# Two-block transformer trunk with spatial gating, attention and routed top-two experts

A Trainium2 kernel in raw Bass, and a series of changes to it. Each change is traced through the code, then its result is given.

The kernel runs 256 tokens of width 1024 through an even block (gated spatial mixing, a chunked recurrent mixer and a dense FFN) and an odd block (attention and a top-two expert layer). Weights arrive in pieces in a ring; ScalarE writes the high part of each piece, Vector subtracts to get the low part, and PE forms each product from three matmuls into one of eight PSUM banks. Norms, activations and evacuations are shared between ScalarE and Vector, and the Pool engine masks tiles. Each engine has its own program, and counting semaphores such as `lo_done`, `piece_used`, `act_evac` and `prep_done` order them. The expert layer gathers up to 128 tokens per item by a selection matmul, runs the FFN on them and scatters the result back into `h`, with extra items when an expert has more than 128 tokens.

## The inputs

The reference program's inputs, by name, type and shape:

~~~text
x: float32 [1, 256, 1024]
e_norm1: float32 [1, 1024]
e_w_in: float32 [1, 1024, 3080]
e_sgu_ln_g: float32 [1, 512]
e_sgu_ln_b: float32 [1, 512]
e_sgu_w: float32 [1, 8, 128, 128]
e_sgu_b: float32 [1, 8, 128]
e_conv_w: float32 [1, 4, 1536]
e_a_log: float32 [1, 4]
e_dt_bias: float32 [1, 4]
e_o_norm: float32 [1, 128]
e_w_out: float32 [1, 1024, 1024]
e_norm2: float32 [1, 1024]
e_ffn_w1: float32 [1, 1024, 2816]
e_ffn_w3: float32 [1, 1024, 2816]
e_ffn_w2: float32 [1, 2816, 1024]
o_norm1: float32 [1, 1024]
o_w_qkv: float32 [1, 1024, 3072]
o_w_out: float32 [1, 1024, 1024]
o_norm2: float32 [1, 1024]
o_router: float32 [1, 1024, 8]
o_moe_w1: float32 [1, 8, 1024, 2816]
o_moe_w3: float32 [1, 8, 1024, 2816]
o_moe_w2: float32 [1, 8, 2816, 1024]
final_norm: float32 [1024]
~~~

## The kernel

This version passes the check below. Parts that the changes do not touch are left out, as marked.

~~~python
import math
from contextlib import ExitStack
import concourse.bass as bass
from concourse import mybir
F32 = mybir.dt.float32
F32R = mybir.dt.float32r
I32 = mybir.dt.int32
ALU = mybir.AluOpType
ACT = mybir.ActivationFunctionType
AX = mybir.AxisListType
P = 128
EPS = 1e-6
EXP_LN = "natural_log_exp_and_others"
def trunk(nc, x, e_norm1, e_w_in, e_sgu_ln_g, e_sgu_ln_b, e_sgu_w, e_sgu_b, e_conv_w, e_a_log,
          e_dt_bias, e_o_norm, e_w_out, e_norm2, e_ffn_w1, e_ffn_w3, e_ffn_w2, o_norm1, o_w_qkv,
          o_w_out, o_norm2, o_router, o_moe_w1, o_moe_w3, o_moe_w2, final_norm, out):
    SEQ, D = x.shape[1], x.shape[2]
    TILES, DC = SEQ // P, D // P
    SGU_W = e_sgu_ln_g.shape[1]
    G = e_sgu_w.shape[1]
    GD = SGU_W // G
    H = e_a_log.shape[1]
    DK = e_o_norm.shape[1]
    KCONV = e_conv_w.shape[1]
    CONV_C = e_conv_w.shape[2] // P
    CH = 64
    NCH = SEQ // CH
    U = H * TILES
    SB_H, SB_D = 16, 64
    FF = e_ffn_w1.shape[2]
    FC = FF // P
    NE = o_router.shape[2]
    CW = 256
    SLOTS = P
    NB = SEQ // SLOTS
    NK = NB * NE
    assert TILES == 2 and DC == 8 and DK == P and U == 8 and FC == 22
    LEVELS = 6
    assert 2 ** LEVELS == CH
    QKV0, GATE0, BA0 = 2 * SGU_W, 2 * SGU_W + CONV_C * P, e_w_in.shape[2] - 2 * H
    R_EVEN, RING, SPLITS = 5, 11, 3
    N_IN, N_OUT, N_QKV = 12, D // CW, 3 * D // CW
    N_QK = 2 * D // CW
    FG = FF // CW
    PER = 3 * FG
    A_OUT, A_FFN = N_IN, N_IN + N_OUT
    A_QKV = A_FFN + PER
    A_WO = A_QKV + N_QKV
    A_MOE = A_WO + N_OUT
    assert PER % RING == 0 and PER % SPLITS == 0 and FG == 11
    HC = DC // 2
    def at_up(g, half):
        return (3 * g - 1 if g else 0) + half
    def at_down(g):
        return 3 * g + 4 if g < FG - 1 else PER - 1
    ITEM = {at_up(g, half): ("up", g, half) for g in range(FG) for half in range(2)}
    ITEM.update({at_down(g): ("down", g, 0) for g in range(FG)})
    assert sorted(ITEM) == list(range(PER))
    ALL_PARTS, HEAD, REST = range(PER), range(2), range(2, PER)
    SCAT_BANKS = (6, 7, 2, 6)
    OUT_BANKS = (0, 1, 4, 5)
    def slot_of(i):
        return i % R_EVEN if i < A_FFN else (i - A_FFN) % RING
    slots = [slot_of(i) for i in range(A_MOE + PER + SPLITS)]
    def before_it(i):
        same = [m for m in range(i) if slots[m] == slots[i]]
        return same[-1] if same else None
    def arrivals(i):
        return 32 * sum(slots[m] == slots[i] for m in range(i + 1))
    PER_SLOT = 32 * PER // RING
# ... lines 71 to 79 left out
    with ExitStack() as ctx:
        def sb(name, shape, dt=F32, stack=ctx):
            return stack.enter_context(nc.sbuf_tensor(name, shape, dt))
        def sem(name):
            return ctx.enter_context(nc.semaphore(name))
        PIECE = DC * CW
# ... lines 86 to 148 left out
        NZ = 384
# ... lines 150 to 177 left out
        ps = ctx.enter_context(nc.psum_tensor("ps", [P, 8, 512], F32))
        def two(b):
            return ps[:, b:b + 2, :].rearrange("p b n -> p (b n)")
# ... lines 181 to 227 left out
        def used(eng, i, n=None):
            eng.wait_ge(piece_used, i + 1 if n is None else n * PER + (i + 1))
        def count(n, per, c):
            return c if n is None else n * per + c
        def product(pe, o, a_hi, a_lo, b_hi, b_lo, first, last):
            pe.matmul(o, a_hi, b_hi, start=first, stop=False)
            pe.matmul(o, a_hi, b_lo, start=False, stop=False)
            return pe.matmul(o, a_lo, b_hi, start=False, stop=last)
# ... lines 236 to 302 left out
            def after(ins):
                own[0] += 1
                ins.then_inc(pool_own, 1)
                pool.wait_ge(pool_own, own[0])
            def keep(t, pattern, base, cm, op=ALU.is_ge, fill=0.0):
                after(pool.affine_select(out=t, in_=t, pattern=pattern, compare_op=op, fill=fill, base=base,
                                         channel_multiplier=cm))
# ... lines 310 to 367 left out
            def diag(t):
                return t[:, 0:2 * P].rearrange("p (a n) -> p a n", a=2)
            def mask_sp(i):
                pool.wait_ge(sp_ready, i + 1)
                pool.tensor_tensor(diag(sp_m[:, i % 2]), diag(sp_m[:, i % 2]), mask2, ALU.mult).then_inc(spm_ready, 1)
            def mask_att(i):
                pool.wait_ge(att_exp, i + 1)
                pool.tensor_tensor(diag(att[:, i % 2]), diag(att[:, i % 2]), mask2, ALU.mult).then_inc(att_ready, 1)
# ... lines 376 to 383 left out
        def _(act):
            own = [0]
            def after(ins):
                own[0] += 1
                ins.then_inc(act_own, 1)
                act.wait_ge(act_own, own[0])
            def norm(k, transposed=True, between=None):
                for t in range(TILES):
                    if k:
                        act.wait_ge(h_ready, TILES * (k - 1) + t + 1)
                    else:
                        act.wait_ge(ld_x[t], 16)
                    after(act.activation(xn[:, t, :], h[:, t, :], ACT.Square, accum_out=stat[:, k, t:t + 1]))
                    after(act.activation(stat[:, k, 2 + t:3 + t], stat[:, k, t:t + 1], ACT.Ln, scale=1.0 / D, bias=eps_col))
                    act.activation(stat[:, k, 4 + t:5 + t], stat[:, k, 2 + t:3 + t], ACT.Exp, scale=-0.5).then_inc(rinv_ready, 1)
                if between is not None:
                    between()
                if transposed:
                    for b in range(4):
                        act.wait_ge(xnT_done, 4 * k + b + 1)
                        act.activation(x_hi[:, 2 * b:2 * b + 2, :], ps[:, b, :].rearrange("p (c n) -> p c n", c=2),
                                       ACT.Copy).then_inc(xh_ready, 1)
            def split_hi(i, n=None):
                if n is None:
                    act.wait_ge(ring_in[slots[i]], arrivals(i))
                    if i >= SPLITS:
                        used(act, i - SPLITS)
                else:
                    act.wait_ge(ring_in[slots[i]], n * PER_SLOT + arrivals(i))
                    used(act, i - SPLITS, n)
                act.activation(w_hi[i % SPLITS][:, :], ring[slots[i]][:, :], ACT.Copy).then_inc(hi_done, 1)
            act.wait_ge(vec_own, 1)
            act.preload_act_table_set(EXP_LN)
            norm(0, between=lambda: split_hi(0))
            split_hi(1)
            act.wait_ge(ld_ba, 16)
            act.activation(ba_hi[:, :, :], w_ba[:, :, :], ACT.Copy).then_inc(bah_ready, 1)
            split_hi(2)
            act.wait_ge(ba_sb, 1)
            act.activation(small[:, 1], ba[:, :, 0:H], ACT.Exp, scale=-1.0).then_inc(gb_act, 1)
            act.wait_ge(ld_small, 32)
            act.activation(small[:, 2, 0, :], small[:, 0, 1, :], ACT.Exp).then_inc(gb_act, 1)
            act.wait_ge(gb_vec, 1)
            after(act.activation(small[:, 5], small[:, 4], ACT.Exp, scale=-1.0))
            act.activation(small[:, 6], small[:, 5], ACT.Ln, bias=one_col).then_inc(gb_act, 1)
            act.preload_act_table(ACT.Silu)
            def copy_conv(i):
# ... lines 431 to 436 left out
                for m in range(2):
                    c = (KCONV - 1) * CONV_C + 2 * i + m
                    ins = act.activation(qkvT[:, 2 * i + m, :], ps[:, i % 4, m * SEQ:(m + 1) * SEQ], ACT.Copy,
                                         scale=colt[:, c:c + 1])
                ins.then_inc(act_evac, 1)
            def silu_conv(i):
                act.wait_ge(conv_done, i + 1)
                act.activation(qkvT[:, 2 * i:2 * i + 2, :], qkvT[:, 2 * i:2 * i + 2, :], ACT.Silu).then_inc(silu_even, 1)
            flat_row = exp_row[:, :, :, :].rearrange("p h t n -> p (h t n)")
            for i in range(6):
# ... lines 447 to 453 left out
                if i == 4:
                    act.wait_ge(silu_even, 4)
                    act.activation(rn[:, :, :], qkvT[:, 0:2 * H, :], ACT.Square).then_inc(sq_ready, 1)
            silu_conv(5)
            act.preload_act_table_set(EXP_LN)
# ... lines 459 to 468 left out
            def evac_gate(i):
                used(act, i)
                act.activation(yT[:, 4 + 2 * (i - 6):6 + 2 * (i - 6), :], ps[:, i - 2, :].rearrange("p (c n) -> p c n", c=2),
                               ACT.Copy).then_inc(act_evac, 1)
                split_hi(i + SPLITS)
            evac_gate(6)
# ... lines 475 to 491 left out
            for i in (8, 9):
                used(act, i)
                act.activation(v_nat[:, :, (i - 8) * CW:(i - 7) * CW], ps[:, 4 + i % 2, :].rearrange("p (t n) -> p t n", t=TILES),
                               ACT.Gelu_apprx_tanh).then_inc(act_evac, 1)
                split_hi(i + SPLITS)
            for i in (10, 11):
                used(act, i)
                act.activation(yT[:, 2 * (i - 10):2 + 2 * (i - 10), :], ps[:, 4 + i % 2, :].rearrange("p (c n) -> p c n", c=2),
                               ACT.Gelu_apprx_tanh).then_inc(act_evac, 1)
                split_hi(i + SPLITS)
            act.preload_act_table(ACT.Silu)
            act.wait_ge(act_evac, 8)
            act.activation(yT[:, 4:8, :], yT[:, 4:8, :], ACT.Silu).then_inc(gate_ready, 1)
            act.preload_act_table_set(EXP_LN)
# ... lines 506 to 528 left out
            def ffn(tiles, first, unit0, group0, ahead, n=None, parts=ALL_PARTS, extra={}):
                def silu(g):
                    used(act, first + at_up(g, 1), n)
                    for t in range(tiles):
                        bank = 4 + (tiles * g + t) % (tiles + 1)
                        if tiles * g + t >= 1 or n is not None:
                            act.wait_ge(act_ready, count(n, FG, unit0 + tiles * (g - 1) + t + 1))
                        act.activation(silu_s[:, t, :], ps[:, bank, 0:CW], ACT.Silu).then_inc(silu_done, 1)
                def turned(g):
                    act.wait_ge(hT_done, count(n, FG, group0 + g + 1))
                    if g >= 2:
                        used(act, first + at_down(g - 2), n)
                    act.activation(hT_hi[:, g % 2, :, 0:tiles * P], ps[:, 7 if tiles == 2 else 3, 0:2 * tiles * P].rearrange(
                        "p (j n) -> p j n", j=2), ACT.Copy).then_inc(hTh_ready, 1)
                for p in parts:
                    kind, g, half = ITEM[p]
                    if kind == "up" and half == 1:
                        silu(g)
                    if kind == "up" and half == 0 and g >= 1:
                        turned(g - 1)
                    if p == PER - 2:
                        turned(FG - 1)
                    if p in extra:
                        extra[p]()
                    if p + SPLITS < PER + ahead:
                        split_hi(first + p + SPLITS, n)
            act.preload_act_table(ACT.Silu)
            ffn(TILES, A_FFN, 0, 0, SPLITS - 1)
            act.preload_act_table_set(EXP_LN)
            norm(2, between=lambda: split_hi(A_QKV + SPLITS - 1))
            for i in range(N_QK):
                used(act, A_QKV + i)
                src = ps[:, i % 4, :].rearrange("p (c n) -> p c n", c=2)
                if i < 4:
                    ins = act.activation(qT[:, 2 * i:2 * i + 2, :], src, ACT.Copy, scale=float(SB_D) ** -0.5)
                else:
                    ins = act.activation(kT[:, 2 * i - 8:2 * i - 6, :], src, ACT.Copy)
                ins.then_inc(act_evac, 1)
                split_hi(A_QKV + i + SPLITS)
            def log_part(i):
# ... lines 569 to 579 left out
            def evac_v(j):
                used(act, A_QKV + N_QK + j)
                act.activation(v_att[:, :, j * CW:(j + 1) * CW], ps[:, 2, :].rearrange("p (t n) -> p t n", t=TILES),
                               ACT.Copy).then_inc(act_evac, 1)
                split_hi(A_QKV + N_QK + j + SPLITS)
            def head_hi(pr):
                act.wait_ge(oh_done, 2 * pr + 2)
                if pr == 0:
                    used(act, A_WO - 1)
                act.activation(x_hi[:, pr, :], ps[:, 6 + pr % 2, 0:SEQ], ACT.Copy).then_inc(oh_hi, 1)
            for i in range(SB_H + 2):
                if i < SB_H:
# ... lines 592 to 603 left out
            norm(3)
            split_hi(A_MOE + 2)
            act.wait_ge(r_d, 1)
            act.activation(r_small[:, 1], r_small[:, 0], ACT.Exp).then_inc(r_exp, 1)
            act.preload_act_table(ACT.Silu)
            def evac_y(n):
                used(act, A_MOE + PER - 1, n)
                act.activation(y_exp[:, 512:D], ps[0:SLOTS, 1, :], ACT.Copy).then_inc(y_act, 1)
            def evac_xg(k):
                for b in range(2):
                    act.wait_ge(gather_done, k * 2 + (b + 1))
                    act.activation(x_hi[:, 4 * b:4 * b + 4, 0:SLOTS], ps[:, 6 + b, :].rearrange("p (c n) -> p c n", c=4),
                                   ACT.Copy).then_inc(xgh_ready, 1)
            def expert(n, ahead, parts):
                def before_end():
                    if ahead:
                        evac_xg(n + 1)
                    evac_y(n)
                ffn(1, A_MOE, TILES * FG, FG, ahead, n, parts, {PER - 1: before_end})
            evac_xg(0)
# ... lines 624 to 627 left out
            expert(NE - 1, 0, REST)
            act.wait_ge(items_ready, 1)
            n_more = act.value_load(item_i[0:1, 0, 0:1], min_val=0, max_val=7)
            with act.If(n_more > 0):
# ... lines 632 to 639 left out
        def _(pe):
# ... lines 641 to 652 left out
            def x_part(k, c):
                if k is not None and c % 2 == 0:
                    pe.wait_ge(xl_ready, 4 * k + c // 2 + 1)
            def piece(i, **dims):
                pe.wait_ge(lo_done, i + 1)
                return [w[i % SPLITS][:, :].rearrange("p (c n) -> p c n", c=DC) for w in (w_hi, w_lo)]
            def project_T(i, bank, parts=range(2), fresh=None):
                hi, lo = piece(i)
                for m in parts:
                    ms = slice(m * P, (m + 1) * P)
                    for c in range(DC):
                        x_part(fresh, c)
                        last = product(pe, ps[:, bank, m * SEQ:(m + 1) * SEQ], hi[:, c, ms], lo[:, c, ms], x_hi[:, c, :],
                                       x_lo[:, c, :], c == 0, c == DC - 1)
                if m == 1:
                    last.then_inc(piece_used, 1)
            def project_N(i, bank, parts=range(TILES)):
                hi, lo = piece(i)
                for t in parts:
# ... lines 672 to 683 left out
            def narrow_turn(bank, zT):
                n = zT.shape[0]
                for t in range(TILES):
                    last = pe.transpose(ps[:, bank, t * n:(t + 1) * n], zT[:, t * P:(t + 1) * P], ident[0:n, 0:n])
                return last
# ... lines 689 to 693 left out
            pe.wait_ge(bal_ready, 1)
            narrow(7, ba_hi, ba_lo).then_inc(ba_done, 1)
            def decay_rows():
                pe.wait_ge(consts_ready, 1)
# ... lines 698 to 706 left out
            def beta_rows():
                pe.wait_ge(gc_sb, 1)
                for u in range(U):
                    last = mm(two(6)[:, u * P:(u + 1) * P], small[:, 3, u % TILES, u // TILES:u // TILES + 1].to_broadcast([P, P]),
                              ident[:, :], start=True, stop=True)
                last.then_inc(row_done, 1)
            for i in range(1, 6):
                if i >= 4:
                    pe.wait_ge(act_evac, i - 3)
                if i == 1:
                    project_T(1, 1, [0])
                    pe.wait_ge(baT_ready, 1)
                    narrow_turn(7, ba_T).then_inc(ba_done, 1)
                    project_T(1, 1, [1])
                else:
                    project_T(i, i % 4)
                if i == 1:
                    pe.wait_ge(ld_ws, 32)
                    for g in range(G):
                        last = pe.transpose(two(4)[:, g * P:(g + 1) * P], ws_raw[:, g, :], ident[:, :])
                    last.then_inc(wsT_done, 1)
                if i == 2:
                    decay_rows()
                if i == 4:
                    beta_rows()
            pe.wait_ge(sq_ready, 1)
            pe.wait_ge(act_evac, 6)
            for b in (2, 3, 0, 1):
                last = mm(ps[:, b, :], ones[:, :], rn[:, 2 * b:2 * b + 2, :].rearrange("p a b -> p (a b)"), start=True, stop=True)
# ... lines 736 to 741 left out
            for m, src in enumerate((kbT, qkvT)):
# ... lines 743 to 747 left out
                last.then_inc(kk_done, 1)
            pe.wait_ge(act_evac, 8)
            pe.wait_ge(silu_even, 6)
            for m in range(2):
# ... lines 752 to 756 left out
            def gate_mix():
                pe.wait_ge(v_ready, TILES)
                pe.wait_ge(act_evac, 12)
                for t in range(TILES):
                    for g in range(G):
# ... lines 762 to 857 left out
            def ffn(tiles, first, unit0, group0, x, n=None, between=None, parts=ALL_PARTS, fresh=None):
                nb, t_bank = tiles + 1, 7 if tiles == 2 else 3
                def up(g, half):
                    i = first + at_up(g, half)
                    if n is not None and g == 0:
                        pe.wait_ge(xgl_ready, n * 2 + (half + 1))
                    pe.wait_ge(lo_done, count(n, PER, i + 1))
                    hi, lo = (w[i % SPLITS][:, :].rearrange("p (c n) -> p c n", c=HC) for w in (w_hi, w_lo))
                    for t in range(tiles):
                        u = tiles * g + t
                        if half == 0 and (u >= nb or n is not None):
                            pe.wait_ge(act_ready, count(n, FG, unit0 + max(u - nb + 1, 0)))
                        tok = slice(t * P, (t + 1) * P)
                        for c in range(HC):
                            cc = half * HC + c
                            x_part(fresh if g == 0 and t == 0 else None, cc)
                            last = product(pe, ps[:, 4 + u % nb, :], x[0][:, cc, tok], x[1][:, cc, tok], hi[:, c, :],
                                           lo[:, c, :], cc == 0, cc == DC - 1)
                    last.then_inc(piece_used, 1)
                def turn(g):
                    pe.wait_ge(act_ready, count(n, FG, unit0 + tiles * (g + 1)))
                    if n is not None and g == 0:
                        pe.wait_ge(back_ready, n + 1)
                    elif g:
                        pe.wait_ge(hTl_ready, count(n, FG, group0 + g))
                    for j in range(2):
                        for t in range(tiles):
                            at = (j * tiles + t) * P
                            last = pe.transpose(ps[:, t_bank, at:at + P], h_act[:, g % 2, t, j * P:(j + 1) * P], ident[:, :])
                    last.then_inc(hT_done, 1)
                def down(g):
                    i = first + at_down(g)
                    pe.wait_ge(lo_done, count(n, PER, i + 1))
                    pe.wait_ge(hTl_ready, count(n, FG, group0 + g + 1))
                    for j in range(2):
                        for t in range(tiles):
                            tok = slice(t * P, (t + 1) * P)
                            for hf in range(2):
                                cs = slice(j * D + hf * 512, j * D + (hf + 1) * 512)
                                last = product(pe, ps[:, 2 * t + hf, :], hT_hi[:, g % 2, j, tok], hT_lo[:, g % 2, j, tok],
                                               w_hi[i % SPLITS][:, cs], w_lo[i % SPLITS][:, cs],
                                               g == 0 and j == 0, g == FG - 1 and j == 1)
                    last.then_inc(piece_used, 1)
                for p in parts:
                    kind, g, half = ITEM[p]
                    if kind == "up":
                        up(g, half)
                        if half == 0 and g:
                            turn(g - 1)
                    else:
                        if g == FG - 1:
                            turn(g)
                            if between is not None:
                                between()
                        down(g)
# ... lines 913 to 915 left out
            for i in range(N_QK):
                if i >= 4:
                    pe.wait_ge(act_evac, 12 + i - 3)
                project_T(A_QKV + i, i % 4, fresh=2 if i == 0 else None)
            pe.wait_ge(act_evac, 12 + N_QK)
            def scores(i):
                rows = slice((i % 2) * SB_D, (i % 2 + 1) * SB_D)
# ... lines 923 to 928 left out
            def sums_after(i):
# ... lines 930 to 934 left out
                mm(o[:, 2 * P:NZ], neg_after[:, :], sp_m[:, i % 2, 2 * P:NZ], start=True, stop=False)
                mm(o[:, 2 * P:NZ], neg_ones[:, :], sp_m[:, i % 2, P:2 * P], start=False, stop=True).then_inc(after_done, 1)
            def head_o(i):
                pe.wait_ge(att_ready, i + 1)
                pe.wait_ge(act_evac, 12 + N_QK + i // (CW // SB_D) + 1)
                pr = i // 2
                if pr >= 2:
# ... lines 942 to 949 left out
            for i in range(SB_H + 2):
                if i < N_QKV - N_QK:
                    if i:
                        pe.wait_ge(act_evac, 12 + N_QK + i)
                    project_N(A_QKV + N_QK + i, 2)
                if i + 2 < SB_H:
# ... lines 956 to 965 left out
            pe.wait_ge(xl_ready, 4 * 4)
            narrow(6, wr_hi, wr_lo).then_inc(lgt_done, 1)
            pe.wait_ge(lgT_ready, 1)
            narrow_turn(6, logits_T).then_inc(lgt_done, 1)
            pe.wait_ge(sel_ready, 1)
            o = ps[:, 7]
            mm(o[:, 0:NE], before[:, :], r2[:, 3, 0, :], start=True, stop=True)
            mm(o[:, NE:2 * NE], before[:, :], r2[:, 3, 1, :], start=True, stop=False)
            mm(o[:, NE:2 * NE], ones[:, :], r2[:, 3, 0, :], start=False, stop=True).then_inc(pos_done, 1)
            mm(ps[:, 5, 0:NE], ones[:, :], r2[:, 3, 0, :], start=True, stop=False)
            mm(ps[:, 5, 0:NE], ones[:, :], r2[:, 3, 1, :], start=False, stop=True).then_inc(pos_done, 1)
            def gather(k):
                pe.wait_ge(prep_done, k * 4 + 2)
                if not isinstance(k, int):
                    pe.wait_ge(xgl_ready, k * 2)
                for c in range(DC):
                    for t in range(TILES):
                        at = (c % 4) * SLOTS
                        last = mm(ps[:, 6 + c // 4, at:at + SLOTS], xn[:, t, c * P:(c + 1) * P], sel_p[:, t, :],
                                  start=(t == 0), stop=(t == TILES - 1))
                    if c % 4 == 3:
                        last.then_inc(gather_done, 1)
            def way_back(k):
                pe.wait_ge(prep_done, k * 4 + 4)
                pe.wait_ge(hTl_ready, k * FG + FG)
                for t in range(TILES):
                    last = pe.transpose(ps[0:SLOTS, 3, t * P:(t + 1) * P], sel_w[:, t, :], ident[:, :])
                last.then_inc(back_done, 1)
            def scatter(n):
                pe.wait_ge(back_ready, n + 1)
                pe.wait_ge(y_act, n + 1)
                pe.wait_ge(y_vec, n + 1)
                for m in range(4):
                    t, hf = m // 2, m % 2
                    if m == 3:
                        pe.wait_ge(scat_added, n * 4 + 1)
                    mm(ps[:, SCAT_BANKS[m], :], back[:, t, :], y_exp[:, hf * 512:(hf + 1) * 512], start=True, stop=True)\
                        .then_inc(scat_done, 1)
            def expert(n, parts, following=None):
                ffn(1, A_MOE, TILES * FG, FG, (x_hi, x_lo), n, following, parts)
            gather(0)
            pe.wait_ge(counts_read, 1)
            expert(0, HEAD)
            way_back(0)
            with pe.Fori(0, NE - 1) as n:
                expert(n, REST, lambda: gather(n + 1))
                expert(n + 1, HEAD)
                scatter(n)
                way_back(n + 1)
            expert(NE - 1, REST)
            scatter(NE - 1)
            pe.wait_ge(items_ready, 1)
            n_more = pe.value_load(item_i[0:1, 0, 0:1], min_val=0, max_val=7)
            with pe.If(n_more > 0):
# ... lines 1020 to 1025 left out
        def _(vec):
            own = [0]
            def after(ins):
                own[0] += 1
                ins.then_inc(vec_own, 1)
                vec.wait_ge(vec_own, own[0])
            tt, ts, stt = vec.tensor_tensor, vec.tensor_scalar, vec.scalar_tensor_tensor
# ... lines 1033 to 1035 left out
            after(vec.memset(qscale_col, -0.5 * math.log(DK)))
            def norm(k, last=False, between=None):
                vec.wait_ge(ld_gain[k % 2], 16 * (k // 2 + 1))
                for t in range(TILES):
                    vec.wait_ge(rinv_ready, TILES * k + t + 1)
                    stt(xn[:, t, :], h[:, t, :], stat[:, k, 4 + t:5 + t], gain[:, k % 2, :], ALU.mult, ALU.mult)\
                        .then_inc(out_ready if last else xn_ready, 1)
                if between is not None:
                    between()
                if not last:
                    for b in range(4):
                        vec.wait_ge(xh_ready, 4 * k + b + 1)
                        cs = slice(2 * b, 2 * b + 2)
                        tt(x_lo[:, cs, :], ps[:, b, :].rearrange("p (c n) -> p c n", c=2), x_hi[:, cs, :].bitcast(F32),
                           ALU.subtract).then_inc(xl_ready, 1)
            def split_lo(i, n=None):
                vec.wait_ge(hi_done, count(n, PER, i + 1))
                tt(w_lo[i % SPLITS][:, :], ring[slots[i]][:, :], w_hi[i % SPLITS][:, :].bitcast(F32),
                   ALU.subtract).then_inc(lo_done, 1)
            def conv(i):
                vec.wait_ge(act_evac, i + 1)
                for k in range(KCONV - 1):
                    for c in (2 * i, 2 * i + 1):
                        w = colt[:, k * CONV_C + c:k * CONV_C + c + 1]
                        ins = stt(qkvT[:, c, :], conv_in[:, c, k:k + SEQ], w, qkvT[:, c, :], ALU.mult, ALU.add)
                    if k < KCONV - 2:
                        after(ins)
                ins.then_inc(conv_done, 1)
            for t in range(TILES):
                vec.wait_ge(ld_x[t], 16)
            norm(0, between=lambda: split_lo(0))
            split_lo(1)
            vec.wait_ge(bah_ready, 1)
            tt(ba_lo[:, :, :], w_ba[:, :, :], ba_hi[:, :, :].bitcast(F32), ALU.subtract).then_inc(bal_ready, 1)
            split_lo(2)
            vec.wait_ge(rows_done, 1)
            vec.tensor_copy(colt[:, 0:KCONV * CONV_C + 1], ps[:, 6, 0:KCONV * CONV_C + 1]).then_inc(colt_ready, 1)
            vec.wait_ge(ba_done, 1)
            vec.tensor_copy(ba_T, ps[0:2 * H, 7, 0:SEQ]).then_inc(baT_ready, 1)
            vec.wait_ge(ba_done, 2)
            vec.tensor_copy(ba[:, :, :], ps[:, 7, 0:2 * U].rearrange("p (t n) -> p t n", t=TILES)).then_inc(ba_sb, 1)
            vec.wait_ge(ba_sb, 1)
            vec.wait_ge(ld_small, 32)
            after(tt(small[:, 14], ba[:, :, H:2 * H], small[:, 0, 0, :].unsqueeze(1).to_broadcast([P, TILES, H]), ALU.add))
            stt(small[:, 4], small[:, 14], -1.0, small[:, 14], ALU.mult, ALU.max).then_inc(gb_vec, 1)
            vec.wait_ge(gb_act, 1)
            after(ts(small[:, 1], small[:, 1], 1.0, None, ALU.add))
            after(vec.reciprocal(small[:, 3], small[:, 1]))
            vec.wait_ge(gb_act, 3)
            after(stt(small[:, 15], small[:, 14], 0.0, small[:, 6], ALU.max, ALU.add))
            stt(small[:, 7], small[:, 15], -1.0, small[:, 2, 0, :].unsqueeze(1).to_broadcast([P, TILES, H]),
                ALU.mult, ALU.mult).then_inc(g_ready, 1)
            vec.wait_ge(wsT_done, 1)
            vec.tensor_copy(wsT[:, :, :].rearrange("p g n -> p (g n)"), two(4)).then_inc(wsT_ready, 1)
            for i in range(3):
                conv(i)
                split_lo(i + SPLITS)
            vec.wait_ge(gc_done, 1)
            after(vec.tensor_copy(small[:, 8:10].rearrange("p a t h -> p (a t h)"), ps[:, 6, 0:2 * U]))
            tt(small[:, 11], small[:, 9], small[:, 8], ALU.subtract).then_inc(gc_sb, 1)
            for i in range(3, 6):
                conv(i)
                split_lo(i + SPLITS)
                if i == 3:
# ... lines 1100 to 1111 left out
            vec.wait_ge(rn_ready, 2)
            tt(qkvT[:, 0:H, :], qkvT[:, 0:H, :], rn[:, 0:H, :], ALU.mult).then_inc(kb_ready, 1)
            split_lo(9)
            vec.wait_ge(gcols_act, 1)
# ... lines 1116 to 1126 left out
            for u in range(U):
                hd, t = u // TILES, u % TILES
                ts(vb[:, u, :], two(6)[:, u * P:(u + 1) * P], small[:, 3, t, hd:hd + 1], None, ALU.mult).then_inc(vb_ready, 1)
            def ln_stats():
                vec.wait_ge(act_evac, 10)
                for t in range(TILES):
                    after(vec.bn_stats(bn[:, t, :], v_nat[:, t, :]))
                vec.bn_aggr(mv[:, 0, :], bn[:, 0, :])
                vec.bn_aggr(mv[:, 1, :], bn[:, 1, :]).then_inc(ln_var, 1)
            def layernorm():
                vec.wait_ge(ln_rstd, 1)
                vec.wait_ge(ld_lng, 32)
                for t in range(TILES):
                    after(ts(v_nat[:, t, :], v_nat[:, t, :], mv[:, t, 0:1], stat_ln[:, 1, t:t + 1], ALU.subtract, ALU.mult))
                    after(tt(v_nat[:, t, :], v_nat[:, t, :], ln_g, ALU.mult))
                    tt(v_nat[:, t, :], v_nat[:, t, :], ln_b, ALU.add).then_inc(v_ready, 1)
            def gate_out():
                vec.wait_ge(mix_done, 1)
# ... lines 1145 to 1151 left out
            def units4(t):
                return t.unsqueeze(1).to_broadcast([P, 4, P])
# ... lines 1154 to 1239 left out
            def ffn(tiles, first, unit0, group0, ahead, n=None, parts=ALL_PARTS, extra={}):
                def multiply(g):
                    for t in range(tiles):
                        bank = 4 + (tiles * g + t) % (tiles + 1)
                        vec.wait_ge(silu_done, count(n, FG, unit0 + tiles * g + t + 1))
                        if t == 0 and g >= 2:
                            vec.wait_ge(hT_done, count(n, FG, group0 + g - 1))
                        tt(h_act[:, g % 2, t, :], silu_s[:, t, :], ps[:, bank, CW:2 * CW], ALU.mult).then_inc(act_ready, 1)
                def turned(g):
                    vec.wait_ge(hTh_ready, count(n, FG, group0 + g + 1))
                    tt(hT_lo[:, g % 2, :, 0:tiles * P], ps[:, 7 if tiles == 2 else 3, 0:2 * tiles * P].rearrange("p (j n) -> p j n", j=2),
                       hT_hi[:, g % 2, :, 0:tiles * P].bitcast(F32), ALU.subtract).then_inc(hTl_ready, 1)
                for p in parts:
                    kind, g, half = ITEM[p]
                    if kind == "up" and half == 1:
                        multiply(g)
                    if kind == "up" and half == 0 and g >= 1:
                        turned(g - 1)
                    if p == PER - 2:
                        turned(FG - 1)
                    if p in extra:
                        extra[p]()
                    if p + SPLITS < PER + ahead:
                        split_lo(first + p + SPLITS, n)
# ... lines 1264 to 1277 left out
            def log_att(i):
                vec.wait_ge(after_done, i + 1)
                vec.wait_ge(w_ready, i + 1)
                tt(w_log[:, i % 2], w_log[:, i % 2], ps[:, 3 + i % 3, 0:NZ], ALU.add).then_inc(la_ready, 1)
            def head_out(pr):
                vec.wait_ge(oh_hi, pr + 1)
                tt(x_lo[:, pr, :], ps[:, 6 + pr % 2, 0:SEQ], x_hi[:, pr, :].bitcast(F32), ALU.subtract).then_inc(oh_ready, 1)
# ... lines 1285 to 1302 left out
            vec.wait_ge(lgt_done, 1)
            vec.tensor_copy(logits_T, ps[0:NE, 6, 0:SEQ]).then_inc(lgT_ready, 1)
            vec.wait_ge(lgt_done, 2)
            after(vec.tensor_copy(logits[:, :, :].rearrange("p t e -> p (t e)"), ps[:, 6, 0:TILES * NE]))
            TE = TILES * NE
# ... lines 1308 to 1310 left out
            def four(a):
                return a.rearrange("p (t e) f -> p t e f", t=TILES)
# ... lines 1313 to 1323 left out
            after(ts(r2[:, 2], r2[:, 0], 1.0, None, ALU.is_equal))
            tt(r2[:, 3], r2[:, 1], r2[:, 2], ALU.add).then_inc(sel_ready, 1)
            tt(r2[:, 4], r2[:, 1], lgf, ALU.mult)
            after(tt(r2[:, 5], r2[:, 2], lgf, ALU.mult))
            after(tt(r2[:, 4], r2[:, 5], r2[:, 4], ALU.subtract))
            vec.tensor_reduce(r_small[:, 0], r2[:, 4], AX.X, ALU.add).then_inc(r_d, 1)
            vec.wait_ge(sel_ready, 1)
            vec.wait_ge(pos_done, 1)
            place = ps[:, 7, 0:2 * NE].rearrange("p (t e) -> p t e", t=TILES)
            for b in range(NB):
# ... lines 1334 to 1336 left out
            after(last)
            vec.tensor_copy(col6[:, 0:2], table[:, 0:2, :, 0:1]).then_inc(prep_col, 1)
            vec.wait_ge(prep_col, 1)
            def places():
                for t in range(TILES):
                    ts(sel_p[:, t, :], iota[:, 0:SLOTS], col6[:, 0, t], col6[:, 1, t], ALU.is_equal, ALU.mult).then_inc(prep_done, 1)
            def places_gated():
                for t in range(TILES):
                    ts(sel_w[:, t, :], iota[:, 0:SLOTS], col6[:, 0, t], col6[:, 2, t], ALU.is_equal, ALU.mult).then_inc(prep_done, 1)
            places()
            vec.wait_ge(pos_done, 2)
            vec.tensor_copy(counts[0:1, :], ps[0:1, 5, 0:NE]).then_inc(counts_read, 1)
            vec.wait_ge(r_exp, 1)
            after(ts(r_small[:, 2], r_small[:, 1], 1.0, None, ALU.add))
            after(vec.reciprocal(r_small[:, 3], r_small[:, 2]))
            after(tt(r_small[:, 4], r_small[:, 3], r_small[:, 1], ALU.mult))
            for t in range(TILES):
                after(ts(r2[:, 6, t], r2[:, 1, t], r_small[:, 3, t:t + 1], None, ALU.mult))
                after(stt(r2[:, 7, t], r2[:, 2, t], r_small[:, 4, t:t + 1], r2[:, 6, t], ALU.mult, ALU.add))
            for b in range(NB):
                last = vec.tensor_copy(table[:, 2, :, b * NE:(b + 1) * NE], r2[:, 7])
            after(last)
            after(vec.tensor_copy(col6[:, 2:3], table[:, 2:3, :, 0:1]))
            places_gated()
            def list_items():
                for b in range(1, NB):
                    after(ts(li[0:1, 0, (b - 1) * NE:b * NE], counts[0:1, :], float(SLOTS * b), None, ALU.is_gt))
                after(vec.tensor_tensor_scan(li[0:1, 1, :], ones[0:1, 0:NK - NE], li[0:1, 0, :], 0.0, ALU.mult, ALU.add))
                after(tt(li[0:1, 2, :], li[0:1, 0, :], iota[0:1, NE:NK], ALU.mult))
                after(tt(li3[0:1], li[0:1, 1, :].unsqueeze(1).to_broadcast([1, 8, NK - NE]),
                         iota[0:1, 1:9].unsqueeze(2).to_broadcast([1, 8, NK - NE]), ALU.is_equal))
                after(tt(li3[0:1], li3[0:1], li[0:1, 2, :].unsqueeze(1).to_broadcast([1, 8, NK - NE]), ALU.mult))
                after(vec.tensor_reduce(item_f[0:1, 1, :], li3[0:1], AX.X, ALU.add))
                after(ts(item_f[0:1, 2, :], item_f[0:1, 1, :], -float(NE), 0.0, ALU.add, ALU.max))
                after(vec.tensor_copy(item_f[0:1, 0, :], li[0:1, 1, NK - NE - 1:NK - NE].to_broadcast([1, 8])))
                vec.tensor_copy(item_i[:, :, :], item_f).then_inc(items_ready, 1)
            def prep(n, k):
                vec.tensor_copy(col6[:, :, :, :], table[:, :, :, bass.ds(k, 1)]).then_inc(prep_col, 1)
                vec.wait_ge(prep_col, n + 1)
                vec.wait_ge(back_done, n)
                places()
                places_gated()
            def evac_xg(k):
                for b in range(2):
                    vec.wait_ge(xgh_ready, k * 2 + (b + 1))
                    cs = slice(4 * b, 4 * b + 4)
                    tt(x_lo[:, cs, 0:SLOTS], ps[:, 6 + b, :].rearrange("p (c n) -> p c n", c=4), x_hi[:, cs, 0:SLOTS].bitcast(F32),
                       ALU.subtract).then_inc(xgl_ready, 1)
            def evac_back(n):
                vec.wait_ge(back_done, n + 1)
                vec.tensor_copy(back[:, :, :].rearrange("p t n -> p (t n)"), ps[0:SLOTS, 3, 0:SEQ]).then_inc(back_ready, 1)
            def evac_y(n):
                used(vec, A_MOE + PER - 1, n)
                vec.tensor_copy(y_exp[:, 0:512], ps[0:SLOTS, 0, :]).then_inc(y_vec, 1)
            def add_item(n, parts=range(4)):
                for m in parts:
                    t, hf = m // 2, m % 2
                    cs = slice(hf * 512, (hf + 1) * 512)
                    vec.wait_ge(scat_done, n * 4 + (m + 1))
                    tt(h[:, t, cs], h[:, t, cs], ps[:, SCAT_BANKS[m], :], ALU.add).then_inc(scat_added, 1)
            def expert(n, ahead, parts, add_last=None):
                def before_end():
                    if ahead:
                        evac_xg(n + 1)
                    evac_y(n)
                extra = {PER - 1: before_end}
                if add_last is not None:
                    extra[1] = add_last
                ffn(1, A_MOE, TILES * FG, FG, ahead, n, parts, extra)
            evac_xg(0)
            expert(0, SPLITS, HEAD, lambda: evac_back(0))
            list_items()
            with vec.Fori(0, NE - 1) as n:
                prep(n + 1, n + 1)
                expert(n, SPLITS, REST)
                def last_item():
                    add_item(n)
                    evac_back(n + 1)
                expert(n + 1, SPLITS, HEAD, last_item)
            expert(NE - 1, 0, REST)
            add_item(NE - 1)
            vec.wait_ge(items_ready, 1)
            n_more = vec.value_load(item_i[0:1, 0, 0:1], min_val=0, max_val=7)
            with vec.If(n_more > 0):
                with vec.Fori(0, n_more) as it:
                    k = vec.value_load(item_i[0:1, 1, bass.ds(it, 1)], min_val=0, max_val=NK - 1)
                    prep(it + NE, k)
                    for p in range(SPLITS):
# ... lines 1425 to 1428 left out
                    add_item(it + NE)
            vec.wait_ge(items_ready, 1)
            vec.drain().then_inc(h_ready, TILES)
            norm(4, True)
_INS = ['x', 'e_norm1', 'e_w_in', 'e_sgu_ln_g', 'e_sgu_ln_b', 'e_sgu_w', 'e_sgu_b', 'e_conv_w', 'e_a_log',
        'e_dt_bias', 'e_o_norm', 'e_w_out', 'e_norm2', 'e_ffn_w1', 'e_ffn_w3', 'e_ffn_w2', 'o_norm1', 'o_w_qkv',
        'o_w_out', 'o_norm2', 'o_router', 'o_moe_w1', 'o_moe_w3', 'o_moe_w2', 'final_norm']
_OUTS = [((1, 256, 1024), 'float32')]
def kernel(**inputs):
# ... lines 1438 to 1443 left out
    for name in _INS:
        a = _np.ascontiguousarray(inputs[name])
        arrays[f"in_{name}_dram"] = a
        args.append(nc.dram_tensor(f"in_{name}_dram", a.shape, _mybir.dt.from_np(a.dtype), kind="ExternalInput").ap())
    for i, (shape, dtype) in enumerate(_OUTS):
        dt = _mybir.dt.from_np(_np.dtype(dtype))
        args.append(nc.dram_tensor(f"out_{i}_dram", shape, dt, kind="ExternalOutput").ap())
# ... lines 1451 to 1455 left out
~~~

## The check

Each version is built for the chip and then run in the instruction-level simulator with its race detector on. The run must end, and the outputs must be finite and agree with the reference within bounds. A version can fail by a data race (a PSUM bank conflict among them), a semaphore race, a deadlock, NaN or inf, wrong values, a read of memory that it has not written, or a refusal by the build. The simulator fills memory that was never written with NaN and refuses most reads of bytes that still belong to an earlier tile.

## Change 1, to the kernel above

~~~diff
--- before.py
+++ after.py
@@ -972,11 +972,13 @@
             mm(o[:, 0:NE], before[:, :], r2[:, 3, 0, :], start=True, stop=True)
             mm(o[:, NE:2 * NE], before[:, :], r2[:, 3, 1, :], start=True, stop=False)
             mm(o[:, NE:2 * NE], ones[:, :], r2[:, 3, 0, :], start=False, stop=True).then_inc(pos_done, 1)
-            mm(ps[:, 5, 0:NE], ones[:, :], r2[:, 3, 0, :], start=True, stop=False)
-            mm(ps[:, 5, 0:NE], ones[:, :], r2[:, 3, 1, :], start=False, stop=True).then_inc(pos_done, 1)
+            mm(o[:, 2 * NE:3 * NE], ones[:, :], r2[:, 3, 0, :], start=True, stop=False)
+            mm(o[:, 2 * NE:3 * NE], ones[:, :], r2[:, 3, 1, :], start=False, stop=True).then_inc(pos_done, 1)
             def gather(k):
                 pe.wait_ge(prep_done, k * 4 + 2)
-                if not isinstance(k, int):
+                if isinstance(k, int):
+                    pe.wait_ge(counts_read, 1)
+                else:
                     pe.wait_ge(xgl_ready, k * 2)
                 for c in range(DC):
                     for t in range(TILES):
@@ -1004,7 +1006,6 @@
             def expert(n, parts, following=None):
                 ffn(1, A_MOE, TILES * FG, FG, (x_hi, x_lo), n, following, parts)
             gather(0)
-            pe.wait_ge(counts_read, 1)
             expert(0, HEAD)
             way_back(0)
             with pe.Fori(0, NE - 1) as n:
@@ -1345,7 +1346,7 @@
                     ts(sel_w[:, t, :], iota[:, 0:SLOTS], col6[:, 0, t], col6[:, 2, t], ALU.is_equal, ALU.mult).then_inc(prep_done, 1)
             places()
             vec.wait_ge(pos_done, 2)
-            vec.tensor_copy(counts[0:1, :], ps[0:1, 5, 0:NE]).then_inc(counts_read, 1)
+            vec.tensor_copy(counts[0:1, :], ps[0:1, 7, 2 * NE:3 * NE]).then_inc(counts_read, 1)
             vec.wait_ge(r_exp, 1)
             after(ts(r_small[:, 2], r_small[:, 1], 1.0, None, ALU.add))
             after(vec.reciprocal(r_small[:, 3], r_small[:, 2]))
~~~

The change moves the per-expert count sums from bank 5 to columns `2 * NE:3 * NE` of bank 7, and moves PE's `counts_read` wait into `gather(0)`. Two things are to be checked: whether Vector's reads of `place` after `pos_done` 1 are safe beside PE's count matmuls in bank 7, and whether `counts_read` is raised without needing `gather(0)` and before it overwrites bank 7.

PE's position matmuls write `o = ps[:, 7]`, and the last of them raises `pos_done` to 1. The two count matmuls follow on the same queue with no wait before them. They now write `o[:, 2 * NE:3 * NE]` on all 128 partitions, and only the second raises `pos_done` to 2. Vector's reads of `place`, columns `0:2 * NE` of bank 7, stand behind `vec.wait_ge(pos_done, 1)` and ahead of `vec.wait_ge(pos_done, 2)`. Nothing keeps those reads apart from the count writes. Disjoint columns do not help: the PSUM page of the Trainium skill has any two engines collide on one bank and quadrant, and a colliding read can return wrong data.

For `counts_read`, Vector waits on `sel_ready`, `prep_col` and `pos_done` 2, none of which needs `gather(0)`. `gather(0)` waits for `prep_done` 2, raised by `places()` before the copy, then for `counts_read` 1, and only then writes banks 6 and 7. That place holds, but the bank 7 race comes before it.

Verdict: it fails with a data race.

Result: the version failed with a data race.

~~~text
PsumBankConflict: PSUM bank conflict (core 0): DVE READ(ps) and the earlier PE WRITE(ps) both use PSUM bank 7, partitions 0-31, and nothing orders them: the earlier instruction is PE instruction #2826 and engine DVE is only synchronized with PE instructions through #2824. Two engines may not access one 2048-byte PSUM bank within the same 32-partition quadrant at the same time, reads included and whether or not their bytes overlap (here partitions 0-127 on PE and 0-127 on DVE): the bank is one single-ported RAM per partition and the hardware does not arbitrate. On trn2 the NEFF runs to completion and NRT reports TRAINIUM_NC_ERROR_TYPE_PSUM_COLLISION (NRT_EXEC_COMPLETED_WITH_ERR, code 1004), a colliding read can return corrupted data and a colliding Activation or DVE write is mostly dropped; measured for every pairing of a PE write, an Activation read or write and a DVE read or write in one block, clean across quadrants and across banks. Order the two with a semaphore wait, or put them on different banks. (neuron-cc's scheduler fences such pairs, in a pass concourse does not run; Tile serializes the accesses to each PSUM bank.)
[cut]
~~~

## Change 2, to the kernel above

~~~diff
--- before.py
+++ after.py
@@ -414,11 +414,11 @@
                 act.activation(w_hi[i % SPLITS][:, :], ring[slots[i]][:, :], ACT.Copy).then_inc(hi_done, 1)
             act.wait_ge(vec_own, 1)
             act.preload_act_table_set(EXP_LN)
-            norm(0, between=lambda: split_hi(0))
-            split_hi(1)
+            norm(0)
             act.wait_ge(ld_ba, 16)
             act.activation(ba_hi[:, :, :], w_ba[:, :, :], ACT.Copy).then_inc(bah_ready, 1)
-            split_hi(2)
+            for i in range(SPLITS):
+                split_hi(i)
             act.wait_ge(ba_sb, 1)
             act.activation(small[:, 1], ba[:, :, 0:H], ACT.Exp, scale=-1.0).then_inc(gb_act, 1)
             act.wait_ge(ld_small, 32)
@@ -546,12 +546,12 @@
                         silu(g)
                     if kind == "up" and half == 0 and g >= 1:
                         turned(g - 1)
-                    if p == PER - 2:
-                        turned(FG - 1)
                     if p in extra:
                         extra[p]()
                     if p + SPLITS < PER + ahead:
                         split_hi(first + p + SPLITS, n)
+                    if p == PER - 2:
+                        turned(FG - 1)
             act.preload_act_table(ACT.Silu)
             ffn(TILES, A_FFN, 0, 0, SPLITS - 1)
             act.preload_act_table_set(EXP_LN)
@@ -610,8 +610,8 @@
                 used(act, A_MOE + PER - 1, n)
                 act.activation(y_exp[:, 512:D], ps[0:SLOTS, 1, :], ACT.Copy).then_inc(y_act, 1)
             def evac_xg(k):
+                act.wait_ge(gather_done, k + 1)
                 for b in range(2):
-                    act.wait_ge(gather_done, k * 2 + (b + 1))
                     act.activation(x_hi[:, 4 * b:4 * b + 4, 0:SLOTS], ps[:, 6 + b, :].rearrange("p (c n) -> p c n", c=4),
                                    ACT.Copy).then_inc(xgh_ready, 1)
             def expert(n, ahead, parts):
~~~

The change regroups ScalarE's first `split_hi` calls after `norm(0)`, puts `turned(FG - 1)` after that step's `split_hi`, and replaces the per-bank `gather_done` waits in `evac_xg` with one. Two things are to be checked: whether the new `split_hi` and `turned` order leaves no circular wait with PE and Vector, and whether `gather_done` at `k + 1` means banks 6 and 7 are both complete.

Vector issues both `xn_ready` ops of `norm(0, ...)` before `split_lo(0)` asks for `hi_done` 1, so ScalarE can finish `norm(0)` first. It then raises `bah_ready` and `hi_done` 1 to 3, and `split_hi` 0 to 2 wait only on `ring_in`. At `p` = 31, `PER - 2`, the early `split_hi(first + 34)` waits for piece `first + 31`, which is `down(9)`. That needs `hTl_ready` only through group 9, not `turned(10)`. Vector then waits for `hTh_ready` and `hi_done`, both already on their way from ScalarE. No circle arises.

`gather(k)` raises `gather_done` twice: at `c` = 3 when bank 6 is full and at `c` = 7 when bank 7 is full. At `k` = 0 the single wait is for 1, which covers bank 6 alone. The `b` = 1 copy then reads all 512 columns of `ps[:, 7, :]` with no further wait, while PE may still be issuing the eight matmuls for `c` = 4 to 7. ScalarE's read and PE's write share bank 7 in every quadrant, unordered. At `k` = 1 the wait for 2 is met by `gather(0)` alone. The copy races from the first gather on.

Verdict: it fails with a data race.

Result: the version failed with a data race.

~~~text
PsumBankConflict: PSUM bank conflict (core 0): Activation READ(ps) and the earlier PE WRITE(ps) both use PSUM bank 7, partitions 0-31, and nothing orders them: the earlier instruction is PE instruction #2842 and engine Activation is only synchronized with PE instructions through #2834. Two engines may not access one 2048-byte PSUM bank within the same 32-partition quadrant at the same time, reads included and whether or not their bytes overlap (here partitions 0-127 on PE and 0-127 on Activation): the bank is one single-ported RAM per partition and the hardware does not arbitrate. On trn2 the NEFF runs to completion and NRT reports TRAINIUM_NC_ERROR_TYPE_PSUM_COLLISION (NRT_EXEC_COMPLETED_WITH_ERR, code 1004), a colliding read can return corrupted data and a colliding Activation or DVE write is mostly dropped; measured for every pairing of a PE write, an Activation read or write and a DVE read or write in one block, clean across quadrants and across banks. Order the two with a semaphore wait, or put them on different banks. (neuron-cc's scheduler fences such pairs, in a pass concourse does not run; Tile serializes the accesses to each PSUM bank.)
[cut]
~~~

## Change 3, to the kernel above

~~~diff
--- before.py
+++ after.py
@@ -1004,7 +1004,6 @@
             def expert(n, parts, following=None):
                 ffn(1, A_MOE, TILES * FG, FG, (x_hi, x_lo), n, following, parts)
             gather(0)
-            pe.wait_ge(counts_read, 1)
             expert(0, HEAD)
             way_back(0)
             with pe.Fori(0, NE - 1) as n:
~~~

The change removes PE's explicit wait on `counts_read` between `gather(0)` and `expert(0, HEAD)`. Two things are to be checked: whether PE writes nothing to bank 5 between the count matmuls and its first `xgl_ready` wait in `up`, and whether that `xgl_ready` value implies that Vector's copy from bank 5 into `counts` has finished.

The count matmuls write `ps[:, 5, 0:NE]` and raise `pos_done` to 2. PE then runs `gather(0)`, which writes `ps[:, 6 + c // 4, ...]` for `c` = 0 to 7: banks 6 and 7. In `expert(0, HEAD)`, `up(0, 0)` waits for `xgl_ready` 1 before any matmul. With `nb` = 2 both halves of unit 0 go to bank 4 + 0 % 2 = 4, and `way_back(0)` writes bank 3. Bank 5 is first taken by unit 1 in `up(1, 0)`, item 2, inside `REST`. PE leaves bank 5 alone until after `xgl_ready` 1 and 2.

`xgl_ready` is first raised by Vector's `evac_xg(0)`. Vector's program puts the copy into `counts` before it, with the `r_small` and `r2` steps under `after` and `places_gated()` between. The VectorE page of the Trainium skill draws an op's last input as consumed before the next op issues, and the `after` steps also wait until ops behind the copy have completed, so bank 5 has been read by then. The copy itself needs nothing from PE past `pos_done` 2, which PE raises ahead of `gather(0)`, so no circle forms. The order survives without the explicit wait.

Verdict: it passes the check.

Result: the version passed the check.

## Change 4, to the kernel above

~~~diff
--- before.py
+++ after.py
@@ -713,14 +713,10 @@
             for i in range(1, 6):
                 if i >= 4:
                     pe.wait_ge(act_evac, i - 3)
+                project_T(i, i % 4)
                 if i == 1:
-                    project_T(1, 1, [0])
                     pe.wait_ge(baT_ready, 1)
                     narrow_turn(7, ba_T).then_inc(ba_done, 1)
-                    project_T(1, 1, [1])
-                else:
-                    project_T(i, i % 4)
-                if i == 1:
                     pe.wait_ge(ld_ws, 32)
                     for g in range(G):
                         last = pe.transpose(two(4)[:, g * P:(g + 1) * P], ws_raw[:, g, :], ident[:, :])
~~~

The change issues both halves of `project_T(1, 1)` together on PE, ahead of the `baT_ready` wait and `narrow_turn`, instead of placing them around those two. Two things are to be checked: whether everything `project_T(1, 1)` waits for is produced without needing the second `ba_done` increment, and whether bank 7 and `ba_T` stay intact and correctly ordered through the later `narrow_turn`.

`project_T(1, 1)` with `parts=range(2)` waits in `piece(1)` for `lo_done` 2; `fresh` is `None`, so `x_part` waits for nothing. Vector raises that count in `split_lo(1)`, ahead of both of its `ba_done` waits. `split_lo(1)` needs `hi_done` 2 from `split_hi(1)`, which waits only on `ring_in` since 1 < `SPLITS`, and which ScalarE issues before `act.wait_ge(ba_sb, 1)`. The full projection can finish without the second `ba_done`.

Its 2 × 8 × 3 = 48 matmuls write bank 1 only. Bank 7 keeps the product behind `ba_done` 1 until Vector has copied it to `ba_T`. That copy raises `baT_ready`, which PE still awaits before `narrow_turn(7, ba_T)` writes 2 × 8 columns of bank 7. Vector reads them into `ba` only after `ba_done` 2. `beta_rows` writes `two(6)`, banks 6 and 7, behind `gc_sb`, which Vector raises after that read and its own `ba_sb` wait. `piece_used` still rises once, at `m == 1`, and the TensorE page of the Trainium skill has matmuls complete in program order. Both places hold.

Verdict: it passes the check.

Result: the version passed the check.
